# A change to a kernel

A Trainium2 kernel in Tile. Each change is traced through the code before it is run; then its result is given, and at the end why.

## The inputs

From the reference program:

~~~python
D_MODEL = 1024
BATCH = 1
SEQ = 1024
DEPTH = 1
DEC_BATCH = 1
DEC_SEQ = 512
PAST_LEN = 128
A_HEADS = 8
A_HEAD_DIM = 128
A_WIDTH = A_HEADS * A_HEAD_DIM
B_WIDTH = D_MODEL
CONV_WIDTH = 3
CHUNK = 64
EPS = 1e-6
F_MIN = 1e-20
SPLIT_WIDTHS = (A_WIDTH, A_WIDTH, A_WIDTH, A_WIDTH, A_WIDTH, B_WIDTH, B_WIDTH, B_WIDTH, B_WIDTH, D_MODEL, D_MODEL)
PROJ_WIDTH = sum(SPLIT_WIDTHS)
SPLIT_POINTS = tuple(sum(SPLIT_WIDTHS[:j + 1]) for j in range(len(SPLIT_WIDTHS) - 1))
kernel_name = "hgrn2_shortconv_gated_hybrid_encoder"
_drawn_inputs = setup_inputs
def setup_inputs(seed: int = 0) -> dict:
    key = jax.random.key(seed)
    ks = jax.random.split(key, 14)
    f32 = jnp.float32
    nrm = jax.random.normal
    return {
        "x_prompt": nrm(ks[0], (BATCH, SEQ, D_MODEL), f32),
        "x_sample": nrm(ks[1], (DEC_BATCH, DEC_SEQ, D_MODEL), f32),
        "norm_g": 1.0 + 0.05 * nrm(ks[2], (DEPTH, D_MODEL), f32),
        "w_in": nrm(ks[3], (DEPTH, D_MODEL, PROJ_WIDTH), f32) * (D_MODEL ** -0.5),
        "lb_fwd": 1.0 + 0.1 * nrm(ks[4], (DEPTH, A_WIDTH), f32),
        "lb_bwd": 1.0 + 0.1 * nrm(ks[5], (DEPTH, A_WIDTH), f32),
        "hnorm_g": 1.0 + 0.05 * nrm(ks[6], (DEPTH, A_WIDTH), f32),
        "conv_w": nrm(ks[7], (DEPTH, CONV_WIDTH, B_WIDTH), f32) * (CONV_WIDTH ** -0.5),
        "conv_b": 0.02 * nrm(ks[8], (DEPTH, B_WIDTH), f32),
        "w_a": nrm(ks[9], (DEPTH, A_WIDTH, D_MODEL), f32) * (A_WIDTH ** -0.5),
        "w_b": nrm(ks[10], (DEPTH, B_WIDTH, D_MODEL), f32) * (B_WIDTH ** -0.5),
        "w_o": nrm(ks[11], (DEPTH, D_MODEL, D_MODEL), f32) * (D_MODEL ** -0.5),
        "final_g": 1.0 + 0.05 * nrm(ks[12], (D_MODEL,), f32),
    }
def setup_inputs(seed=0):
    import zlib
    import numpy as np
    out = dict(_drawn_inputs(seed))
    spreads = {}
    factors = {'hnorm_g': 3.718, 'conv_b': 8.0}
    for name, (base, spread) in spreads.items():
        noise = np.random.default_rng([zlib.crc32(name.encode()), seed]).standard_normal(out[name].shape)
        drawn = base * np.exp(spread * noise) if base else spread * noise
        out[name] = __import__('jax').numpy.asarray(drawn.astype(out[name].dtype))
    for name, factor in factors.items():
        out[name] = (out[name] * factor).astype(out[name].dtype)
    return out
~~~

## The kernel

This version passes the check below. Parts that the changes do not touch are left out, as marked.

~~~python
from contextlib import ExitStack
from functools import partial
import numpy as np
import concourse.bass as bass
import concourse.tile as tile
from concourse import mybir
from concourse._compat import with_exitstack
F32 = mybir.dt.float32
F32R = mybir.dt.float32r
U8 = mybir.dt.uint8
AF = mybir.ActivationFunctionType
ALU = mybir.AluOpType
PSUM = bass.MemoryType.PSUM
DRAM = bass.MemoryType.DRAM
P = 128
D = 1024
NH = 8
KT = 8
TB = 512
CPB = TB // P
Q32 = 32
EPS = 1e-6
F_MIN = 1e-20
SMALL = (1, 2, 4, 8, 16)
LEVELS = SMALL + (32, 64)
SPLIT = {n: i * NH for i, n in enumerate(("q", "ff", "fb", "i", "za", "cB", "cC", "cx", "zb", "ga", "gb"))}
WARM = 14
PASSES = ((0, 0), (0, 1), (1, 0))
def ap(t, start, dims):
    full = t[:]
    return bass.AP(full.tensor, full.offset + start, [list(full.ap[0]), *[list(d) for d in dims]])
@with_exitstack
def trunk_kernel(ctx: ExitStack, tc: tile.TileContext, xs, w, outs, masks_d, ident_d):
    nc = tc.nc
    V, A, G, T = nc.vector, nc.scalar, nc.gpsimd, nc.tensor
    load = store = nc.sync.dma_start
    const = ctx.enter_context(tc.tile_pool(name="const", bufs=1))
    dram = ctx.enter_context(tc.tile_pool(name="dram", bufs=1, space=DRAM))
# ... lines 39 to 41 left out
    ident = const.tile([P, P], F32, name="ident")
    neghalf = const.tile([P, CPB], F32, name="neghalf")
    V.memset(neghalf, -0.5)
    def split(hi, lo, src):
        A.activation(hi, src, AF.Copy)
        V.tensor_tensor(lo, src, hi.bitcast(F32), op=ALU.subtract)
    def load_split(wp, src, shape, bufs=5):
        raw = wp.tile([P, 1024], F32, name="w_raw", bufs=2)
        hl = [wp.tile([P, 1024], F32R, name=f"w_{s}", bufs=bufs) for s in "hl"]
        load(raw.rearrange("p (a b) -> p a b", a=shape[0]), src)
        split(*hl, raw)
        return [t.rearrange("p (a b) -> p a b", a=shape[0]) for t in hl]
    def block_weights(wp, mat, j, bufs=5):
        return load_split(wp, mat[:, j * P:(j + 1) * P].rearrange("(k p) c -> p k c", p=P), (KT, P), bufs)
    def wide_weights(wp, mat, col, bufs=5):
        return [load_split(wp, mat[k2 * 256:(k2 + 1) * 256, col:col + 512].rearrange("(k p) c -> p k c", p=P), (2, 512), bufs)
                for k2 in range(4)]
    def mm_tokens(out, lhs, parts):
        for k in range(KT):
            for n, (a, b) in enumerate(PASSES):
                T.matmul(out, lhs(k, a), parts[k // 2][b][:, k % 2, :],
                         start=k == 0 and n == 0, stop=k == KT - 1 and n == 2)
    def mm_channels(out, whl, rhs):
        for k in range(KT):
            for n, (a, b) in enumerate(PASSES):
                T.matmul(out, whl[a][:, k, :], rhs(k, b), start=k == 0 and n == 0, stop=k == KT - 1 and n == 2)
    def rsqrt(pool, t, name):
        r = pool.tile(list(t.shape), F32, name=f"rs_{name}")
        G.tensor_tensor(r, t, neghalf[:, :t.shape[-1]], op=ALU.pow)
        return r
    def x_tile(pool, i):
        y = pool.tile([P, D], F32, name="x_sb", bufs=5)
        load(y, x_tiles[i])
        return y
    def normed(pool, i, gain, ahead=()):
        y = ahead.pop(0) if ahead else x_tile(pool, i)
        ss = pool.tile([P, 1], F32, name="ss")
        A.activation(pool.tile([P, D], F32, name="junk", bufs=1), y, AF.Square, scale=D ** -0.5, accum_out=ss)
        V.tensor_scalar_add(ss, ss, EPS)
        r = rsqrt(pool, ss, "x")
        for c in range(0, D, 512):
            V.scalar_tensor_tensor(y[:, c:c + 512], y[:, c:c + 512], r, gain[:, c:c + 512], op0=ALU.mult, op1=ALU.mult)
        return y
    keep = ctx.enter_context(tc.tile_pool(name="keep", bufs=1, reuse_waits="tile"))
    def slot(pool, i):
        return [pool.tile([P, 4, TB], F32R, name=f"s{i}_{x}") for x in "hl"]
    hs_d = dram.tile([P, KT, TB], F32, name="hs_d")
    v_d = dram.tile([12, P, D], F32, name="v_d")
    zg_d = dram.tile([NH, P, 2 * TB], F32, name="zg_d")
    fkq_d = [dram.tile([NH, P, 5, TB], F32, name=f"fkq_d{t}") for t in range(2)]
    def by_block(name):
        p, q = dram.tile([KT, P, 2 * TB], F32, name=f"{name}_p"), dram.tile([KT, P, TB], F32, name=f"{name}_s")
        return [p, q], [p[:, :, 0:TB], p[:, :, TB:2 * TB], q]
    (cz_x, cz_d), (oz_x, oz_d), (pb_x, _), (m_x, _), (ga_x, ga_d), (gb_x, gb_d) = (
        by_block(n) for n in ("cz", "oz", "pb", "m", "sga", "sgb"))
    sg_d = {"ga": ga_d, "gb": gb_d}
    def gate_value(out, z, h):
        A.activation(out, z, AF.Sigmoid)
        V.scalar_tensor_tensor(out, z, hgc[:, h:h + 1], out, op0=ALU.mult, op1=ALU.mult)
    def forget(f, k, raw, d, h):
        A.activation(f, raw, AF.Sigmoid)
        A.activation(k, raw, AF.Sigmoid, scale=-1.0)
        V.tensor_scalar(f, f, omls[d][:, h:h + 1], lbs[d][:, h:h + 1], op0=ALU.mult, op1=ALU.add)
        V.tensor_scalar_max(f, f, F_MIN)
        V.tensor_scalar_mul(k, k, omls[d][:, h:h + 1])
    def conv(out, u, j):
        n = out.shape[-1]
        V.tensor_scalar(out, u[:, 1:1 + n], cw[:, 1, j:j + 1], cb[:, j:j + 1], op0=ALU.mult, op1=ALU.add)
        V.scalar_tensor_tensor(out, u[:, 0:n], cw[:, 0, j:j + 1], out, op0=ALU.mult, op1=ALU.add)
        V.scalar_tensor_tensor(out, u[:, 2:2 + n], cw[:, 2, j:j + 1], out, op0=ALU.mult, op1=ALU.add)
    outer, right, left, order_pe = (ExitStack() for _ in range(4))
    with ExitStack() as st:
        pool = lambda name, **k: st.enter_context(tc.tile_pool(name=name, **k))
        hp = pool("htp", bufs=1, reuse_waits="tile")
        B = {n: slot(keep if i < 2 else hp, i) for i, n in enumerate(("B11", "T2", "T3", "T1", "B21", "T4", "B22"))}
        vst, p0st = ExitStack(), ExitStack()
        wv, pv = (vst.enter_context(tc.tile_pool(name=n, bufs=1)) for n in ("wv", "pv"))
        psv = vst.enter_context(tc.tile_pool(name="psv", bufs=1, space=PSUM))
        p0 = p0st.enter_context(tc.tile_pool(name="p0", bufs=2, side="right"))
        B["B12"] = [pv.tile([P, 4, TB], F32R, name=f"B12_{s}") for s in "hl"]
        def transposed(y, half):
            tp = psv.tile([P, 4, P], F32, name="tp", bufs=4)
            for k in range(4):
                T.transpose(tp[:, k, :], y[:, (4 * half + k) * P:(4 * half + k + 1) * P], ident)
            return tp
        def pure(c):
            for t in range(2):
                y = normed(p0, t * CPB + c, gain, x_ahead)
                for half in range(2):
                    n, cols = f"B{half + 1}{t + 1}", slice(c * P, (c + 1) * P)
                    tp = transposed(y, half)
                    split(*(z[:, :, cols] for z in B[n]), tp)
        def mixed(k):
            t = wp.tile([P, 4, TB], F32, name="w2_raw", bufs=2)
            q = {n: t[:, i, :] for i, n in enumerate(("B11", "B12", "B21", "B22"))}
            for n in q:
                V.tensor_tensor(q[n], B[n][0][:, k, :].bitcast(F32), B[n][1][:, k, :].bitcast(F32), op=ALU.add)
            for n, x, y in (("B11", "B12", "B11"), ("B12", "B22", "B12"), ("B22", "B22", "B11"), ("B21", "B21", "B22")):
                V.tensor_tensor(q[n], q[x], q[y], op=ALU.subtract)
            for n, x in (("T2", "B22"), ("T3", "B12"), ("T1", "B11"), ("T4", "B21")):
                split(*(z[:, k, :] for z in B[n]), q[x])
        def value_weights(col):
            parts = []
            for k in range(0, KT, 2):
                hl = [wv.tile([P, 2, 256], F32R, name=f"v_{s}", bufs=7) for s in "hl"]
                raw = wv.tile([P, 2, 256], F32, name="v_raw", bufs=2)
                c0 = SPLIT["i"] * P + col
                load(raw, w["w_in"][k * P:(k + 2) * P, c0:c0 + 256].rearrange("(k p) c -> p k c", p=P))
                split(*hl, raw)
                parts += [[z[:, i, :] for z in hl] for i in range(2)]
            return parts
        def prompt_values(col, parts, c):
            for t in range(2):
                pp = psv.tile([P, 256], F32, name="pp", bufs=4)
                for k in range(KT):
                    for m, (a, b) in enumerate(PASSES):
                        T.matmul(pp, B[f"B{k // 4 + 1}{t + 1}"][a][:, k % 4, c * P:(c + 1) * P], parts[k][b],
                                 start=k == 0 and m == 0, stop=k == KT - 1 and m == 2)
                s = pv.tile([P, 256], F32, name="st", bufs=2)
                A.copy(s, pp)
                store(v_d[t * CPB + c, :, col:col + 256], s)
        gain = p0.tile([P, D], F32, name="gain", bufs=1)
# ... lines 164 to 166 left out
        idle = p0.tile([P, P], F32, name="idle", bufs=1)
        V.memset(idle, 0.0)
        for n in range(WARM):
            T.matmul(psv.tile([P, 4, P], F32, name="tp", bufs=4)[:, 0, :], idle, idle, start=True, stop=True)
# ... lines 171 to 179 left out
        for c in range(CPB):
            y = normed(p0, 8 + c, gain)
            for half in range(2):
                t = p0.tile([P, 4, P], F32, name="hs")
# ... lines 184 to 187 left out
        for name, src in (("lbb", "lb_bwd"), ("lbf", "lb_fwd")):
            raw = const.tile([P, NH], F32, name=f"raw_{name}")
            load(raw, w[src].rearrange("o (h p) -> p (o h)", p=P))
            e = const.tile([P, NH], F32, name=f"e_{name}")
            V.tensor_tensor(e, raw, raw, op=ALU.subtract)
            A.activation(e, e, AF.Exp)
            r = const.tile([P, NH], F32, name=f"r_{name}")
            V.reciprocal(r, e)
            V.tensor_tensor(r, e, r, op=ALU.mult)
            lb = const.tile([P, NH], F32, name=name)
            V.tensor_tensor(lb, r, r, op=ALU.subtract)
            oml = const.tile([P, NH], F32, name=f"om_{name}")
# ... lines 200 to 202 left out
        hgc = const.tile([P, NH], F32, name="hgc")
        load(hgc, w["hnorm_g"].rearrange("o (h p) -> p (o h)", p=P))
        cw = const.tile([P, 3, NH], F32, name="cw")
        load(cw, w["conv_w"].rearrange("o t (j p) -> p (o t) j", p=P))
        cb = const.tile([P, NH], F32, name="cb")
        load(cb, w["conv_b"].rearrange("o (j p) -> p (o j)", p=P))
        mk_f = const.tile([P, len(SMALL) * Q32], F32, name="mk_f")
        load(mk_f, masks_d)
        mk = const.tile([P, len(SMALL), Q32], U8, name="mk")
# ... lines 212 to 214 left out
        cs = right.enter_context(tc.tile_pool(name="cs", bufs=1, side="right", reuse_waits="tile"))
        wp = st.enter_context(tc.tile_pool(name="wpp", bufs=1, side="right", reuse_waits="tile"))
# ... lines 217 to 225 left out
        def project2(n1, n2, j):
            raw = wp.tile([P, 4, TB], F32, name="w2_raw", bufs=2).rearrange("p (m a) (k c) -> p m (a k) c", m=2, c=P)
# ... lines 228 to 231 left out
            S = cp.tile([P, 4, 4, P], F32, name="w2_S", bufs=1)
            s1, s2, s3, s4 = (S[:, i, :, :] for i in range(4))
            V.tensor_tensor(s1, a21, a22, op=ALU.add)
            V.tensor_tensor(s2, s1, a11, op=ALU.subtract)
            V.tensor_tensor(s3, a11, a21, op=ALU.subtract)
            V.tensor_tensor(s4, a12, s2, op=ALU.subtract)
            def prod(src, b):
                hl = [wp.tile([P, 4, P], F32R, name=f"w2_{s}", bufs=4) for s in "hl"]
                split(*hl, src)
                bank = ps.tile([P, TB], F32, name="pp", bufs=8)
                for k in range(4):
                    for i, (x, y) in enumerate(PASSES):
                        T.matmul(bank, hl[x][:, k, :], B[b][y][:, k, :], start=k == 0 and i == 0, stop=k == 3 and i == 2)
                return bank
            def plus(out, src, b, t):
                p = prod(src, b)
                V.tensor_tensor(out, p, t, op=ALU.add)
                return p
            c11, c12, c21, c22 = (cp.tile([P, TB], F32, name="tmp", bufs=8) for _ in range(4))
            A.copy(c11, prod(a11, "B11"))
            plus(c12, s2, "T2", c11)
            plus(c21, s3, "T3", c12)
            p5 = plus(c22, s1, "T1", c21)
            V.tensor_tensor(c12, p5, c12, op=ALU.add)
            plus(c11, a12, "B21", c11)
            plus(c21, a22, "T4", c21)
            plus(c12, s4, "B22", c12)
            return (c11, c21), (c12, c22)
        for j in range(NH):
            for t, (q, z) in enumerate(project2("q", "za", j)):
                s = cp.tile([P, TB], F32, name="sg", bufs=4)
                A.copy(s, q)
                store(fkq_d[t][j, :, 4, :], s)
                s = cp.tile([P, TB], F32, name="sg", bufs=4)
                gate_value(s, z, j)
                store(zg_d[j, :, t * TB:(t + 1) * TB], s)
            for t, pr in enumerate(project2("ff", "fb", j)):
                for d, z in zip((1, 0), pr):
                    f = cp.tile([P, TB], F32, name="sg", bufs=4)
                    k = cp.tile([P, TB], F32, name="sk", bufs=2)
                    forget(f, k, z, d, j)
                    store(fkq_d[t][j, :, d, :], f)
                    store(fkq_d[t][j, :, 2 + d, :], k)
            cu = cp.tile([P, 2 * TB + 2], F32, name="cu")
            V.memset(ap(cu, 0, [[2 * TB + 1, 2], [1, 1]]), 0.0)
            for t, (x, c) in enumerate(project2("cx", "cC", j)):
                V.tensor_tensor(cu[:, 1 + t * TB:1 + (t + 1) * TB], x, c, op=ALU.mult)
            cv = cp.tile([P, 2 * TB], F32, name="cv")
            conv(cv, cu, j)
            for t, (b, z) in enumerate(project2("cB", "zb", j)):
                o = cv[:, t * TB:(t + 1) * TB]
                V.tensor_tensor(o, b, o, op=ALU.mult)
                s = cp.tile([P, TB], F32, name="sg", bufs=4)
                A.activation(s, z, AF.Sigmoid)
                V.tensor_tensor(s, z, s, op=ALU.mult)
                V.tensor_tensor(o, o, s, op=ALU.mult)
                store(cz_d[t][j], o)
            if j == NH - 1:
                ahead = [cs.tile([P, TB], F32, name="sg", bufs=2) for _ in range(2)]
                ahead += [cs.tile([P, TB + 2], F32, name=n)[:, 0:TB] for n in ("cu", "cv")]
                for i, t in enumerate(ahead):
                    col = SPLIT[("q", "ff")[i // 2]] * P
                    load(t.rearrange("p (k c) -> p k c", c=P),
                         w["w_in"][i % 2 * 512:i % 2 * 512 + 512, col:col + P].rearrange("(k p) c -> p k c", p=P))
            for t, pr in enumerate(project2("ga", "gb", j)):
                for g, z in zip(("ga", "gb"), pr):
                    s = cp.tile([P, TB], F32, name="sg", bufs=4)
                    A.activation(s, z, AF.Sigmoid)
                    store(sg_d[g][t][j], s)
    opened = lambda stack, name, **k: stack.enter_context(tc.tile_pool(name=name, reuse_waits="tile", **k))
    with outer:
        cp = cs
        wp = opened(outer, "wps", bufs=1)
        ps_p = opened(outer, "psa", bufs=1, space=PSUM)
        gp = opened(left, "gs", bufs=1)
        ps = opened(left, "psg", bufs=1, space=PSUM)
        order_pe.enter_context(tc.manual_schedule(engines={T.engine}))
        def gtile(name, shape, bufs=1):
            return gp.tile([P, *shape], F32, name=name, bufs=bufs)
        def bank(name, bufs, shape=(CPB, P)):
            return ps.tile([P, *shape], F32, name=name, bufs=bufs)
        class Group:
            def __init__(self, h, blocks):
                self.h, self.tbs, self.n = h, blocks, len(blocks) * CPB
                self.done = []
        class Block:
            def __init__(self, group, b):
                self.g, self.b, self.tb = group, b, group.tbs[b]
                self.F, self.K, self.q = gtile("F", [2, TB], 3), gtile("K", [2, TB], 3), gtile("q", [TB], 3)
        def loaded(group, b):
            k = Block(group, b)
            src = fkq_d[k.tb][group.h]
            load(k.F, src[:, 0:2, :])
            load(k.K, src[:, 2:4, :])
            load(k.q, src[:, 4, :])
            return k
        def decays(k):
            F, K, q = k.F, k.K, k.q
            k.Q = Q = gtile("Q", [2, TB], 3)
            V.scalar_tensor_tensor(Q, ap(q, 0, [[0, 2], [1, TB]]), float(P) ** -0.5, F, op0=ALU.mult, op1=ALU.mult)
            k.kd = gtile("kd", [TB], 2)
            V.tensor_tensor(k.kd, K[:, 0, :], K[:, 1, :], op=ALU.add)
            Ts = [(F, TB)]
            while Ts[-1][1] > CPB:
                t, m = Ts[-1]
                tn = gtile(f"T{TB * 2 // m}", [2, m // 2], 1 if m // 2 > CPB else 4)
                G.tensor_tensor(tn, ap(t, 0, [[m, 2], [2, m // 2]]), ap(t, 1, [[m, 2], [2, m // 2]]), op=ALU.mult)
                Ts.append((tn, m // 2))
            k.total = Ts[-1][0]
            k.cats = []
            for hs, (t, m) in zip(LEVELS, Ts):
                nb = TB // (2 * hs)
                cat = gtile("cat", [2, TB], 8)
# ... lines 345 to 348 left out
                A.copy(ap(cat, TB, [[2 * hs, nb], [hs, 2], [1, hs]]), qall)
                V.tensor_tensor(kall, kall, ap(t, m + 1, [[2, nb], [-m - 1, 2], [0, hs]]), op=ALU.mult)
                V.tensor_tensor(qall, qall, ap(t, 1, [[2, nb], [m - 1, 2], [0, hs]]), op=ALU.mult)
        def score_products(k, levels):
            pairs = [(k.kd, k.q)] + [(c[:, 0, :], c[:, 1, :]) for c in k.cats[:6]]
            for li in levels:
                if li % 4 == 0:
                    k.sc.append(bank("sc", 2, (4, CPB, Q32)))
                kk, qq = pairs[li]
                for c in range(CPB):
                    for s in range(4):
                        o = c * P + s * Q32
                        t = c * P + (s ^ 1) * Q32 if li == 6 else o
                        T.matmul(k.sc[-1][s * Q32:(s + 1) * Q32, li % 4, c, :], kk[:, o:o + Q32], qq[:, t:t + Q32],
                                 start=True, stop=True)
        def near_scores(k):
            k.sc = []
            score_products(k, range(4))
            k.near = near = gtile("near", [CPB, Q32])
            A.activation(near, k.sc[0][:, 0, :, :], AF.Copy, scale=float(P) ** -0.5)
            for li in range(1, 4):
                pick(k, li)
        def pick(k, li):
            V.copy_predicated(k.near, mk[:, li - 1, :].unsqueeze(1).to_broadcast([P, CPB, Q32]),
                              k.sc[li // 4][:, li % 4, :, :])
        def scores(k):
            score_products(k, range(4, 7))
            for li in range(4, 6):
                pick(k, li)
            k.pt = pt = gtile("pt", [CPB, P], 3)
            for s in range(4):
                r, x = slice(s * Q32, (s + 1) * Q32), slice((s ^ 1) * Q32, ((s ^ 1) + 1) * Q32)
                A.copy(pt[r, :, x], k.sc[1][r, 2, :, :])
                A.copy(pt[r, :, r], k.near[r, :, :])
            far_scores(k)
        def far_scores(k):
            sc = bank("sc", 2, (CPB, 64))
            kk, qq = k.cats[6][:, 0, :], k.cats[6][:, 1, :]
            for c in range(CPB):
                for s in range(2):
                    o, t = c * P + s * 64, c * P + (1 - s) * 64
                    T.matmul(sc[s * 64:(s + 1) * 64, c, :], kk[:, o:o + 64], qq[:, t:t + 64], start=True, stop=True)
            for s in range(2):
                A.copy(k.pt[s * 64:(s + 1) * 64, :, (1 - s) * 64:(2 - s) * 64], sc[s * 64:(s + 1) * 64, :, :])
        def chunks_for(k, d):
            cs = [c for c in range(CPB) if (k.b * CPB + c < k.g.n - 1 if d else k.b * CPB + c > 0)]
            return cs, slice(cs[0], cs[-1] + 1)
        def transpose_keys(k):
            k.kT = []
            for d in (1, 0):
                cs, span = chunks_for(k, d)
                p = bank("u", 2)
                for c in cs:
                    T.transpose(p[:, c, :], k.K[:, d, c * P:(c + 1) * P], ident)
                kT = gtile("kT", [CPB, P], 2)
                A.copy(kT[:, span, :], p[:, span, :])
                k.kT.append(kT)
        def contributions(k):
            g = k.g
            if k.b == 0:
                g.us = gtile(f"us{g.n}", [2, g.n, P])
            for d, kT in zip((1, 0), k.kT):
                cs, span = chunks_for(k, d)
                p = bank("u", 2)
                for c in cs:
                    T.matmul(p[:, c, :], kT[:, c, :], g.v[:, k.b * CPB + c, :], start=True, stop=True)
                A.copy(g.us[:, d, k.b * CPB + span.start:k.b * CPB + span.stop, :], p[:, span, :])
            g.done.append(k)
        def states(g):
            us = g.us
            for d, cs in ((1, range(1, g.n - 1)), (0, range(g.n - 2, 0, -1))):
                for c in cs:
                    t = g.done[c // CPB].total[:, d, c % CPB:c % CPB + 1]
                    V.scalar_tensor_tensor(us[:, d, c, :], us[:, d, c + (1 - 2 * d), :], t, us[:, d, c, :],
                                           op0=ALU.mult, op1=ALU.add)
        def outputs(g, b):
            for k in g.done[b:b + 1]:
                p = bank("o", 1)
                for c in range(CPB):
                    n = k.b * CPB + c
                    cols = slice(c * P, (c + 1) * P)
                    mms = [(k.pt[:, c, :], g.v[:, n, :])]
                    if n > 0:
                        mms.append((k.Q[:, 1, cols], g.us[:, 1, n - 1, :]))
                    if n < g.n - 1:
                        mms.append((k.Q[:, 0, cols], g.us[:, 0, n + 1, :]))
                    for m, (l, r) in enumerate(mms):
                        T.matmul(p[:, c, :], l, r, start=m == 0, stop=m == len(mms) - 1)
                k.oz = oz = gtile("oz", [CPB, P], 3)
                ss = gtile("sso", [CPB], 2)
                for c in range(CPB):
                    A.activation(oz[:, c, :], p[:, c, :], AF.Square, accum_out=ss[:, c:c + 1])
                V.tensor_scalar(ss, ss, 1.0 / P, EPS, op0=ALU.mult, op1=ALU.add)
                r = rsqrt(gp, ss, "o")
                for c in range(CPB):
                    A.activation(oz[:, c, :], p[:, c, :], AF.Copy, scale=r[:, c:c + 1])
        def finish(g):
            for k in g.done:
                p = bank("u", 2)
                for c in range(CPB):
                    T.transpose(p[:, c, :], k.oz[:, c, :], ident)
                V.tensor_tensor(k.oz, p, g.zg[:, k.b * TB:(k.b + 1) * TB].rearrange("p (c t) -> p c t", c=CPB), op=ALU.mult)
                store(oz_d[k.tb][g.h], k.oz.rearrange("p c t -> p (c t)"))
        hT = [slot(keep, i) for i in range(2)]
        with tc.high_priority():
            for k in range(KT // 2):
                hl = [z[:, 2 * (k % 2):2 * (k % 2) + 2, :] for z in hT[k // 2]]
                raw = hl[1].bitcast(F32)
                load(raw, hs_d[:, 2 * k:2 * k + 2, :])
                split(*hl, raw)
        sample = {}
        def wide(half):
            def prepare():
                return wide_weights(wp, w["w_in"], SPLIT["i"] * P + half * 512, 4)
            def multiply(parts):
                for c in range(CPB):
                    pp = ps_p.tile([P, TB], F32, name="pp", bufs=3)
                    mm_tokens(pp, lambda k, a: hT[k // 4][a][:, k % 4, c * P:(c + 1) * P], parts)
                    s = cp.tile([P, TB], F32, name="sg", bufs=2)
                    A.copy(s, pp)
                    store(v_d[8 + c, :, half * 512:(half + 1) * 512], s)
            return prepare, multiply
        def narrow(name, h):
            def prepare():
                if h == 0 and name in ("q", "ff"):
                    hl = [wp.tile([P, 1024], F32R, name=f"w_{s}", bufs=4) for s in "hl"]
                    for i, t in enumerate(ahead[2 * int(name == "ff"):][:2]):
                        split(*(z[:, i * TB:(i + 1) * TB] for z in hl), t)
                    return [z.rearrange("p (k c) -> p k c", c=P) for z in hl]
                return block_weights(wp, w["w_in"], SPLIT[name] + h, 4)
            def multiply(whl):
                pp = ps_p.tile([P, TB], F32, name="pp", bufs=3)
                mm_channels(pp, whl, lambda k, b: hT[k // 4][b][:, k % 4, :])
                use(name, h, pp)
            return prepare, multiply
        def use(name, h, pp):
            if name == "q":
                g = Group(h, (2,))
                sample[h] = Block(g, 0)
                A.copy(sample[h].q, pp)
            elif name in ("ff", "fb"):
                d, k = int(name == "ff"), sample[h]
                forget(k.F[:, d, :], k.K[:, d, :], pp, d, h)
            elif name == "za":
                g = sample[h].g
                g.zg = gtile("zg", [TB], 2)
                gate_value(g.zg, pp, h)
            elif name == "cx":
                sample["cu"] = cu = cp.tile([P, TB + 2], F32, name="cu")
                V.memset(ap(cu, 0, [[TB + 1, 2], [1, 1]]), 0.0)
                A.copy(cu[:, 1:1 + TB], pp)
            elif name == "cC":
                cu = sample["cu"]
                V.tensor_tensor(cu[:, 1:1 + TB], pp, cu[:, 1:1 + TB], op=ALU.mult)
                sample["cv"] = cv = cp.tile([P, TB + 2], F32, name="cv")[:, 0:TB]
                conv(cv, cu, h)
            elif name == "cB":
                V.tensor_tensor(sample["cv"], pp, sample["cv"], op=ALU.mult)
            else:
                s = cp.tile([P, TB], F32, name="sg", bufs=2)
                A.activation(s, pp, AF.Sigmoid)
                if name == "zb":
                    cv = sample["cv"]
                    V.tensor_tensor(s, pp, s, op=ALU.mult)
                    V.tensor_tensor(cv, cv, s, op=ALU.mult)
                    store(cz_d[2][h], cv)
                else:
                    store(sg_d[name][2][h], s)
        later = [wide(1)] + [narrow(n, h) for h in range(NH) for n in ("cx", "cC", "cB", "zb", "gb")]
        later += [narrow("ga", h) for h in range(NH)]
# ... lines 519 to 523 left out
        AHEAD = 3
        def prepare(n):
            while todo and len(ready) < n:
                p, m = todo.pop(0)
                ready.append((m, p()))
        def unit():
            prepare(AHEAD + 1)
            if ready:
                m, x = ready.pop(0)
                m(x)
        def prompt_group(h):
            return Group(h, (0, 1))
        def values(g):
            g.v = gtile(f"v{g.n}", [g.n, P])
            src = v_d[0:8] if g.n == 8 else v_d[8:12]
            load(g.v, src[:, :, g.h * P:(g.h + 1) * P].rearrange("c p e -> p c e"))
        order = []
        groups = [prompt_group(h) for h in range(NH)]
        for h in range(NH):
            order += [(groups[h], 0), (groups[h], 1), (None, h)]
        with tc.high_priority():
            prepare(2)
        nxt = loaded(*order[0])
        unit()
        prev, to_output, to_finish = None, None, None
        for i in range(len(order) + 1):
            cur = None
            if i < len(order):
                cur = nxt if order[i][0] else sample[order[i][1]]
                if i + 1 < len(order) and order[i + 1][0]:
                    nxt = loaded(*order[i + 1])
            if prev:
                near_scores(prev)
                transpose_keys(prev)
            if cur:
                decays(cur)
                if cur.b == 0:
                    values(cur.g)
                    if cur.g.n == 8:
                        cur.g.zg = gtile("zgp", [2 * TB])
                        load(cur.g.zg, zg_d[cur.g.h])
            unit()
            if prev:
# ... lines 567 to 575 left out
            unit()
            to_finish, to_output = to_output, None
            if prev and len(prev.g.done) == len(prev.g.tbs):
                to_output = prev.g
                states(prev.g)
            prev = cur
        unit()
        outputs(to_output, 0)
        if to_finish:
            finish(to_finish)
        unit()
        finish(to_output)
        left.close()
        qp, io = opened(outer, "qp", bufs=1), opened(outer, "io", bufs=4)
        ps = opened(outer, "psc", bufs=1, space=PSUM)
        def operands(O, names, rows):
            def step(k):
                r = [(None, None)] * 2
                for half in range(2):
                    if half == 1 or any(n not in ("B21", "B22") for n in names):
                        t = io.tile([P, 2, TB], F32, name="io")
                        load(t.rearrange("p a b -> p (a b)"), rows(4 * half + k))
                        r[half] = t[:, 0, :], t[:, 1, :]
                (b11, b12), (b21, b22) = r
                def part(n, src):
                    if n in names:
                        split(*(z[:, k, :] for z in O[n]), src)
                def minus(out, x, y, *users):
                    if any(n in names for n in users):
                        V.tensor_tensor(out, x, y, op=ALU.subtract)
                part("B11", b11)
                part("B21", b21)
                part("B22", b22)
                minus(b11, b12, b11, "T1", "T2", "T4")
                part("T1", b11)
                minus(b12, b22, b12, "T3")
                part("T3", b12)
                minus(b22, b22, b11, "T2", "T4")
                part("T2", b22)
                minus(b21, b21, b22, "T4")
                part("T4", b21)
            return [partial(step, k) for k in range(4)]
        def act_parts(src, *slots):
            res = []
            for k in range(KT):
                hl = [z[:, k % 4, :] for z in slots[k // 4]]
                raw = hl[1].bitcast(F32)
                load(raw, src[k])
                split(*hl, raw)
                res.append(hl)
            return res
        def raw_block(src):
            raw = wp.tile([P, 1024], F32, name="w_raw", bufs=2)
            load(raw.rearrange("p (k c) -> p k c", c=P), src)
            return raw
        def products(O, srcs, use, early=False):
            raws = [raw_block(x) for x in srcs(0)]
            i = 0
            while raws:
                raws = two_blocks(O, *raws, partial(use, i), early, partial(srcs, i + 1))
                i += 1
        def two_blocks(O, a1, a2, use, early, later):
            S = wk.tile([P, 2, 1024], F32, name="S")
            halves = lambda t: (t[:, 0:TB], t[:, TB:2 * TB])
            (a11, a12), (a21, a22), (s1, s2), (s3, s4) = (halves(t) for t in (a1, a2, S[:, 0, :], S[:, 1, :]))
            def parts(src):
                hl = [wp.tile([P, 1024], F32R, name=f"w_{x}", bufs=4) for x in "hl"]
                split(*(z[:, 0:src.shape[-1]] for z in hl), src)
                return hl
            def prod(hl, half, n):
                bank = ps.tile([P, TB], F32, name="pw", bufs=4)
                for k in range(4):
                    for i, (x, y) in enumerate(PASSES):
                        c = half * TB + k * P
                        T.matmul(bank, hl[x][:, c:c + P], O[n][y][:, k, :], start=k == 0 and i == 0, stop=k == 3 and i == 2)
                return bank
            def plus(out, p, t):
                V.tensor_tensor(out, p, t, op=ALU.add)
            c11, c12, c21 = (wk.tile([P, TB], F32, name="c", bufs=6) for _ in range(3))
            first = parts(a1)
            A.copy(c11, prod(first, 0, "B11"))
            if early:
                use(0, 0, c11, prod(first, 1, "B21"))
            V.tensor_tensor(s1, a21, a22, op=ALU.add)
            V.tensor_tensor(s2, s1, a11, op=ALU.subtract)
            s12 = parts(S[:, 0, :])
            plus(c12, prod(s12, 1, "T2"), c11)
            V.tensor_tensor(s3, a11, a21, op=ALU.subtract)
            V.tensor_tensor(s4, a12, s2, op=ALU.subtract)
            s34, last = parts(S[:, 1, :]), parts(a22)
            raws = [raw_block(x) for x in later()]
            plus(c21, prod(s34, 0, "T3"), c12)
            p5 = prod(s12, 0, "T1")
            plus(c12, p5, c12)
            use(1, 1, c21, p5)
            if not early:
                use(0, 0, c11, prod(first, 1, "B21"))
            use(1, 0, c21, prod(last, 0, "T4"))
            use(0, 1, c12, prod(s34, 1, "B22"))
            return raws
        def plain(whl, act):
            pp = ps_p.tile([P, TB], F32, name="pp", bufs=3)
            mm_channels(pp, whl, lambda k, b: act[k][b])
            return pp
        def weights_ahead(name, steps):
            whl = [block_weights(wp, w[name], j, 4) for j in range(3)]
            yield None
            for j in range(NH):
                if j + 3 < NH:
                    whl.append(block_weights(wp, w[name], j + 3, 4))
                yield j, whl.pop(0)
                if j % 2 == 0 and steps:
                    steps.pop(0)()
        def branch_b_sample(blocks, act):
            for j, whl in blocks:
                s = io.tile([P, TB], F32, name="io")
                load(s, gb_x[1][j])
                V.tensor_tensor(s, plain(whl, act), s, op=ALU.mult)
                store(pb_x[1][j], s)
        def branch_b_prompt(O):
            s = {}
            def srcs(i):
                js = range(2 * i, min(2 * i + 2, NH))
                for j in js:
                    yield w["w_b"][:, j * P:(j + 1) * P].rearrange("(k p) c -> p k c", p=P)
                for j in js:
                    s[j] = io.tile([P, 2, TB], F32, name="io")
                    load(s[j].rearrange("p a b -> p (a b)"), gb_x[0][j])
            def use(i, m, t, c, more):
                m += 2 * i
                u = wk.tile([P, TB], F32, name="sum", bufs=2)
                V.tensor_tensor(u, more, c, op=ALU.add)
                V.tensor_tensor(s[m][:, t, :], u, s[m][:, t, :], op=ALU.mult)
                if m % 2 != t:
                    store(pb_x[0][m], s[m].rearrange("p a b -> p (a b)"))
            products(O, srcs, use)
        def branch_a(blocks, x, acts):
            n = len(acts)
            for j, whl in blocks:
                if n == 1:
                    both = io.tile([P, 2, TB], F32, name="io")
                    s, s2 = both[:, 0, :], both[:, 1, :]
                else:
                    s, s2 = (io.tile([P, n * TB], F32, name="io") for _ in range(2))
                load(s, ga_x[x][j])
                load(s2, pb_x[x][j])
                for t in range(n):
                    cols = slice(t * TB, (t + 1) * TB)
                    V.tensor_tensor(s[:, cols], plain(whl, acts[t]), s[:, cols], op=ALU.mult)
                V.tensor_tensor(s, s, s2, op=ALU.add)
                store(m_x[x][j], s)
        def output(O):
            xt, ss = {}, {}
            def srcs(i):
                ns = range(2 * i, min(2 * i + 2, 12))
                for n in ns:
                    yield (m_x[0] if n < 8 else m_x[1])[:, :, n % 8 * P:(n % 8 + 1) * P].rearrange("k p c -> p k c")
                for n in ns:
                    xt[n], ss[n] = io.tile([P, 2, TB], F32, name="io"), wk.tile([P, 2], F32, name="ssf", bufs=4)
                    load(xt[n].rearrange("p a b -> p (a b)"), x_tiles[n])
            def use(i, m, h, c, more):
                n = 2 * i + m
                x = xt[n][:, h, :]
                V.tensor_tensor(x, c, x, op=ALU.add)
                V.tensor_tensor(x, more, x, op=ALU.add)
                A.activation(ps.tile([P, TB], F32, name="junk"), x, AF.Square, scale=D ** -0.5, accum_out=ss[n][:, h:h + 1])
                if m != h:
                    V.tensor_scalar(ss[n][:, 0:1], ss[n][:, 0:1], ss[n][:, 1:2], EPS, op0=ALU.add, op1=ALU.add)
                    r = rsqrt(wk, ss[n][:, 0:1], "y")
                    for h in range(2):
                        x, cols = xt[n][:, h, :], slice(h * TB, (h + 1) * TB)
                        V.scalar_tensor_tensor(x, x, r, fg[:, cols], op0=ALU.mult, op1=ALU.mult)
                        store(o_tiles[n][:, cols], x)
            products(O, srcs, use, early=True)
        rows = lambda k: cz_x[0][k]
        O = {n: slot(qp, i) for i, n in ((2, "T1"), (3, "T2"), (4, "T4"))}
        act = act_parts(cz_x[1], slot(qp, 5), slot(qp, 6))
        steps = operands(O, tuple(O), rows)
        while todo or ready:
            unit()
            if steps:
                steps.pop(0)()
        order_pe.close()
        right.close()
        O |= {"B11": slot(keep, 0), "T3": slot(keep, 1)}
        blocks = weights_ahead("w_b", steps + operands(O, ("B11", "T3"), rows))
        next(blocks)
        branch_b_sample(blocks, act)
        O |= {"B21": slot(qp, 5), "B22": slot(qp, 6)}
        for step in operands(O, ("B21", "B22"), rows):
            step()
        stage = ExitStack()
        wk = opened(stage, "wk", bufs=1, side="right")
        branch_b_prompt(O)
        stage.close()
        xp = opened(stage, "xp", bufs=1, side="right")
        rows = lambda k: w["w_o"][k * P:(k + 1) * P, :]
        steps = []
        blocks = weights_ahead("w_a", steps)
        next(blocks)
        acts = [act_parts(oz_d[0], slot(keep, 0), slot(qp, 3)), act_parts(oz_d[1], slot(keep, 1), slot(qp, 2))]
        O = {"T4": slot(qp, 4), "T1": slot(qp, 5), "T2": slot(qp, 6)}
        steps += operands(O, tuple(O), rows)
        branch_a(blocks, 0, acts)
        steps = []
        blocks = weights_ahead("w_a", steps)
        next(blocks)
        acts = [act_parts(oz_d[2], slot(xp, 7), slot(xp, 8))]
        O |= {"B11": slot(keep, 0), "T3": slot(keep, 1), "B21": slot(qp, 3), "B22": slot(qp, 2)}
        steps += operands(O, ("B11", "T3", "B21", "B22"), rows)
        branch_a(blocks, 1, acts)
        stage.close()
        wk = opened(stage, "wk2", bufs=1, side="right")
        fg = wk.tile([P, D], F32, name="fg")
        load(fg, w["final_g"].to_broadcast([P, D]))
        output(O)
        stage.close()
def _masks():
    s, t = np.arange(P)[:, None] % Q32, np.arange(Q32)[None, :]
    return np.concatenate(
        [((s // (2 * h) == t // (2 * h)) & (s // h != t // h)).astype(np.float32) for h in SMALL], axis=1)
def kernel(**inputs):
    import concourse.bacc as bacc
    from concourse.bass_utils import run_bass_kernel_spmd
    nc = bacc.Bacc("TRN2", target_bir_lowering=False, num_devices=1)
    arrays, aps = {}, {}
    def put(name, a):
        a = np.ascontiguousarray(a)
        arrays[f"in_{name}"] = a
        aps[name] = nc.dram_tensor(f"in_{name}", a.shape, mybir.dt.from_np(a.dtype), kind="ExternalInput").ap()
    for name, a in inputs.items():
        a = np.asarray(a)
        if name in ("x_prompt", "x_sample", "w_in", "w_a", "w_b", "w_o"):
            a = a.reshape(a.shape[1:])
        elif name == "final_g":
            a = a.reshape(1, -1)
        put(name, a)
    put("masks", _masks())
    put("ident", np.eye(P, dtype=np.float32))
    outs = [nc.dram_tensor(f"out_{i}", s, F32, kind="ExternalOutput").ap() for i, s in enumerate(((1024, D), (512, D)))]
    with tile.TileContext(nc) as tc:
        trunk_kernel(tc, (aps["x_prompt"], aps["x_sample"]), aps, outs, aps["masks"], aps["ident"])
    r = run_bass_kernel_spmd(nc, [arrays], core_ids=[0])
    return tuple(r.results[0][f"out_{i}"].reshape(1, -1, D) for i in range(2))
~~~

## The check

Each version is built for the chip and then run in the instruction-level simulator with its race detector on. The run must end, and the outputs must be finite and agree with the reference within bounds. A version can fail by a data race, a semaphore race, a deadlock, NaN or inf, wrong values, a read of memory that it has not written, or a refusal by the build. The simulator fills memory that was never written with NaN and refuses most reads of bytes that still belong to an earlier tile. Tile gives a tile its slot at its first write; tiles of one tag take their slots in the order in which the code first writes them, while other ready work may be reordered; a deadlock over slots is found when the kernel is built.

## Change 1, to the kernel above

~~~diff
--- before.py
+++ after.py
@@ -628,11 +628,11 @@
             raw = wp.tile([P, 1024], F32, name="w_raw", bufs=2)
             load(raw.rearrange("p (k c) -> p k c", c=P), src)
             return raw
-        def products(O, srcs, use, early=False):
+        def products(O, srcs, use):
             raws = [raw_block(x) for x in srcs(0)]
             i = 0
             while raws:
-                raws = two_blocks(O, *raws, partial(use, i), early, partial(srcs, i + 1))
+                raws = two_blocks(O, *raws, partial(use, i), i > 0, partial(srcs, i + 1))
                 i += 1
         def two_blocks(O, a1, a2, use, early, later):
             S = wk.tile([P, 2, 1024], F32, name="S")
@@ -668,9 +668,9 @@
             p5 = prod(s12, 0, "T1")
             plus(c12, p5, c12)
             use(1, 1, c21, p5)
+            use(1, 0, c21, prod(last, 0, "T4"))
             if not early:
                 use(0, 0, c11, prod(first, 1, "B21"))
-            use(1, 0, c21, prod(last, 0, "T4"))
             use(0, 1, c12, prod(s34, 1, "B22"))
             return raws
         def plain(whl, act):
@@ -692,40 +692,54 @@
                 load(s, gb_x[1][j])
                 V.tensor_tensor(s, plain(whl, act), s, op=ALU.mult)
                 store(pb_x[1][j], s)
-        def branch_b_prompt(O):
+        def branch_prompt(name, O, finish_block):
             s = {}
             def srcs(i):
                 js = range(2 * i, min(2 * i + 2, NH))
                 for j in js:
-                    yield w["w_b"][:, j * P:(j + 1) * P].rearrange("(k p) c -> p k c", p=P)
+                    yield w[name][:, j * P:(j + 1) * P].rearrange("(k p) c -> p k c", p=P)
                 for j in js:
                     s[j] = io.tile([P, 2, TB], F32, name="io")
-                    load(s[j].rearrange("p a b -> p (a b)"), gb_x[0][j])
+                    load(s[j].rearrange("p a b -> p (a b)"), (gb_x if name == "w_b" else ga_x)[0][j])
             def use(i, m, t, c, more):
                 m += 2 * i
                 u = wk.tile([P, TB], F32, name="sum", bufs=2)
                 V.tensor_tensor(u, more, c, op=ALU.add)
-                V.tensor_tensor(s[m][:, t, :], u, s[m][:, t, :], op=ALU.mult)
-                if m % 2 != t:
-                    store(pb_x[0][m], s[m].rearrange("p a b -> p (a b)"))
+                finish_block(m, t, s[m], u)
             products(O, srcs, use)
-        def branch_a(blocks, x, acts):
-            n = len(acts)
+        def branch_b_prompt(O):
+            left_of = {}
+            def block(m, t, s, u):
+                V.tensor_tensor(s[:, t, :], u, s[:, t, :], op=ALU.mult)
+                left_of[m] = left_of.get(m, 0) + 1
+                if left_of[m] == 2:
+                    store(pb_x[0][m], s.rearrange("p a b -> p (a b)"))
+            branch_prompt("w_b", O, block)
+        def branch_a_prompt(O):
+            pb = {}
+            def block(m, t, s, u):
+                if m not in pb:
+                    pb[m] = io.tile([P, 2, TB], F32, name="io")
+                    load(pb[m].rearrange("p a b -> p (a b)"), pb_x[0][m])
+                    left_of[m] = 0
+                V.tensor_tensor(u, u, s[:, t, :], op=ALU.mult)
+                V.tensor_tensor(s[:, t, :], u, pb[m][:, t, :], op=ALU.add)
+                left_of[m] += 1
+                if left_of[m] == 2:
+                    store(m_x[0][m], s.rearrange("p a b -> p (a b)"))
+            left_of = {}
+            branch_prompt("w_a", O, block)
+        def branch_a_sample(blocks, act):
             for j, whl in blocks:
-                if n == 1:
-                    both = io.tile([P, 2, TB], F32, name="io")
-                    s, s2 = both[:, 0, :], both[:, 1, :]
-                else:
-                    s, s2 = (io.tile([P, n * TB], F32, name="io") for _ in range(2))
-                load(s, ga_x[x][j])
-                load(s2, pb_x[x][j])
-                for t in range(n):
-                    cols = slice(t * TB, (t + 1) * TB)
-                    V.tensor_tensor(s[:, cols], plain(whl, acts[t]), s[:, cols], op=ALU.mult)
+                both = io.tile([P, 2, TB], F32, name="io")
+                s, s2 = both[:, 0, :], both[:, 1, :]
+                load(s, ga_x[1][j])
+                load(s2, pb_x[1][j])
+                V.tensor_tensor(s, plain(whl, act), s, op=ALU.mult)
                 V.tensor_tensor(s, s, s2, op=ALU.add)
-                store(m_x[x][j], s)
+                store(m_x[1][j], s)
         def output(O):
-            xt, ss = {}, {}
+            xt, ss, halves = {}, {}, {}
             def srcs(i):
                 ns = range(2 * i, min(2 * i + 2, 12))
                 for n in ns:
@@ -739,57 +753,55 @@
                 V.tensor_tensor(x, c, x, op=ALU.add)
                 V.tensor_tensor(x, more, x, op=ALU.add)
                 A.activation(ps.tile([P, TB], F32, name="junk"), x, AF.Square, scale=D ** -0.5, accum_out=ss[n][:, h:h + 1])
-                if m != h:
+                halves[n] = halves.get(n, 0) + 1
+                if halves[n] == 2:
                     V.tensor_scalar(ss[n][:, 0:1], ss[n][:, 0:1], ss[n][:, 1:2], EPS, op0=ALU.add, op1=ALU.add)
                     r = rsqrt(wk, ss[n][:, 0:1], "y")
                     for h in range(2):
                         x, cols = xt[n][:, h, :], slice(h * TB, (h + 1) * TB)
                         V.scalar_tensor_tensor(x, x, r, fg[:, cols], op0=ALU.mult, op1=ALU.mult)
                         store(o_tiles[n][:, cols], x)
-            products(O, srcs, use, early=True)
+            products(O, srcs, use)
+        FIRST, LAST = ("B11", "T1", "T2", "T3", "T4"), ("B21", "B22")
+        wk = None
+        def first_operands(slots, rows):
+            O = dict(zip(FIRST, slots))
+            return O, operands(O, FIRST, rows)
+        def last_operands(O, slots, rows):
+            O |= dict(zip(LAST, slots))
+            for step in operands(O, LAST, rows):
+                step()
+        at = {i: (keep if i < 2 else qp, i) for i in range(7)}
+        take = lambda *ns: [slot(*at[n]) for n in ns]
         rows = lambda k: cz_x[0][k]
-        O = {n: slot(qp, i) for i, n in ((2, "T1"), (3, "T2"), (4, "T4"))}
-        act = act_parts(cz_x[1], slot(qp, 5), slot(qp, 6))
-        steps = operands(O, tuple(O), rows)
+        O, steps = first_operands(take(2, 3, 4, 5, 6), rows)
         while todo or ready:
             unit()
             if steps:
                 steps.pop(0)()
         order_pe.close()
         right.close()
-        O |= {"B11": slot(keep, 0), "T3": slot(keep, 1)}
-        blocks = weights_ahead("w_b", steps + operands(O, ("B11", "T3"), rows))
+        wk = opened(outer, "wk", bufs=1, side="right")
+        fg = wk.tile([P, D], F32, name="fg")
+        load(fg, w["final_g"].to_broadcast([P, D]))
+        last_operands(O, take(0, 1), rows)
+        branch_b_prompt(O)
+        rows = lambda k: oz_x[0][k]
+        act = act_parts(cz_x[1], *take(2, 4))
+        O, steps = first_operands(take(5, 3, 6, 0, 1), rows)
+        blocks = weights_ahead("w_b", steps)
         next(blocks)
         branch_b_sample(blocks, act)
-        O |= {"B21": slot(qp, 5), "B22": slot(qp, 6)}
-        for step in operands(O, ("B21", "B22"), rows):
-            step()
-        stage = ExitStack()
-        wk = opened(stage, "wk", bufs=1, side="right")
-        branch_b_prompt(O)
-        stage.close()
-        xp = opened(stage, "xp", bufs=1, side="right")
+        last_operands(O, take(2, 4), rows)
+        branch_a_prompt(O)
         rows = lambda k: w["w_o"][k * P:(k + 1) * P, :]
-        steps = []
+        act = act_parts(oz_x[1], *take(5, 6))
+        O, steps = first_operands(take(0, 1, 2, 3, 4), rows)
         blocks = weights_ahead("w_a", steps)
         next(blocks)
-        acts = [act_parts(oz_d[0], slot(keep, 0), slot(qp, 3)), act_parts(oz_d[1], slot(keep, 1), slot(qp, 2))]
-        O = {"T4": slot(qp, 4), "T1": slot(qp, 5), "T2": slot(qp, 6)}
-        steps += operands(O, tuple(O), rows)
-        branch_a(blocks, 0, acts)
-        steps = []
-        blocks = weights_ahead("w_a", steps)
-        next(blocks)
-        acts = [act_parts(oz_d[2], slot(xp, 7), slot(xp, 8))]
-        O |= {"B11": slot(keep, 0), "T3": slot(keep, 1), "B21": slot(qp, 3), "B22": slot(qp, 2)}
-        steps += operands(O, ("B11", "T3", "B21", "B22"), rows)
-        branch_a(blocks, 1, acts)
-        stage.close()
-        wk = opened(stage, "wk2", bufs=1, side="right")
-        fg = wk.tile([P, D], F32, name="fg")
-        load(fg, w["final_g"].to_broadcast([P, D]))
+        branch_a_sample(blocks, act)
+        last_operands(O, take(5, 6), rows)
         output(O)
-        stage.close()
 def _masks():
     s, t = np.arange(P)[:, None] % Q32, np.arange(Q32)[None, :]
     return np.concatenate(
~~~

### Trace

1. Hunks, in order.
 - `products` loses `early` and passes `i > 0`, which affects the order of `use` calls and the life of `pw` banks.
 - `two_blocks` moves `use(1, 0, c21, prod(last, 0, "T4"))` ahead of the non-early `use(0, 0, ...)`.
 - `branch_b_prompt` becomes `branch_prompt(name, O, finish_block)` plus a callback. Tags are `io` and `sum`; the store trigger is now a count.
 - `branch_a_prompt` is new. It adds an `io` tile `pb[m]` per block, reads `pb_x[0]` and `ga_x[0]`, and writes `m_x[0]`.
 - `branch_a_sample` is the old `n == 1` case.
 - `output` counts halves and drops `early=True`.
 - The driver lines reassign slots s0..s6, open `wk` once on `outer`, load `fg` early and drop `xp`.

2. Early flag and the moved call. Does any product change? Trip 0, not early: c11 = B11 product, c12 = c11 + T2 product, c21 = c12 + T3 product, p5 = T1 product, c12 += p5. The uses then run (1,1), (1,0), (0,0), (0,1). `use` only reads `c` and `more`, and in the branches it writes `u` and `s`, so c21 is intact for (1,0) and c11 for (0,0). Trip 1, early: (0,0) runs first, right after c11 is copied, and the rest follow. The pairs match the old ones. PSUM: `pw` 4, `junk` 1 and `pp` 3 make 8 banks. Each `pw` bank is consumed before a fifth later one is needed: p5 is read by `plus(c12, p5, c12)` and by use (1,1). This closes.

3. Store triggers. Non-early order gives m=1: t=1, then t=0; m=0: t=0, then t=1. The second visit for each m is the store in both orders, so `left_of[m] == 2` fires exactly once, after both halves. In `output`, `halves[n] == 2` comes after both `accum_out` columns are written. This closes.

4. Space. Old `xp` held two slots of 2 x 8 KiB = 32 KiB on the right. New `wk` holds S 8192, c 6 x 2048 = 12288, sum 4096 and fg 4096 = 28672 bytes, plus `ssf` and `rs_y`, which are a few bytes each padded. That stays below the 32768 that fitted on the same side above the same left pools. `qp` still has s2..s6 and `keep` s0, s1. The size is no concern.

5. Names. `wk = None` is later rebound in the same function, and `two_blocks` reads it at call time, after `opened(outer, "wk", ...)`. In `branch_a_prompt`, `left_of = {}` is assigned before `branch_prompt` runs `block`. `oz_x`, `ga_x` and `m_x` all come from `by_block`. `oz_x[0]` is the two-block DRAM tile whose halves are `oz_d[0]` and `oz_d[1]`, written by `finish`. Every name is bound.

6. Slots through the driver. First: B11 s2, T1 s3, T2 s4, T3 s5, T4 s6, then B21 s0 and B22 s1 after the hT readers in the `todo` loop. After `branch_b_prompt`: act takes s2, s4, and `take(5,3,6,0,1)` gives B11 s5, T1 s3, T2 s6, T3 s0, T4 s1. The four steps pop at j = 0, 2, 4, 6, so all run in `branch_b_sample`. B21, B22 then take s2, s4, after the last act reader at j = 7. Each new holder comes after the old one's last traced reader. No slot of s0..s6 is needed by its own successor.

7. `operands` with all of FIRST: b11, b12, b21, b22 are two `io` tiles per step, both loaded since T1 is in the names. The in-place subtractions keep the old order. With LAST only half 1 loads, and no `minus` runs because neither name is a listed user. This closes.

8. `io` in `branch_b_prompt`. The pool is `io = opened(outer, "io", bufs=4)`, and every tile carries the name `io`, so there are four slots. Trip 0: `srcs(0)` loads s[0], s[1]. `raws = [raw_block(x) for x in later()]` exhausts `srcs(1)` before the first `use`, loading s[2], s[3]. Four are live. Uses free s[0] and s[1], and trip 1 loads s[4], s[5] into them. Middle trip 2 likewise; trip 3 calls `srcs(4)` with an empty range and allocates none. Exactly four at the peak.

9. `io` in `branch_a_prompt`. The same `srcs` runs here, plus `pb[m] = io.tile([P, 2, TB], F32, name="io")` inside `block`. Is there a free slot? Trip 0, `early` = `0 > 0` = False, so no `use` runs before `later()`. First writes in code order are load s[0], load s[1], load s[2], load s[3]. Then `use(1, 1, c21, p5)` calls `block(1, 1, ...)`, which loads pb[1], the fifth tile.
 - s[0] is next read in `use(0, 0)` and `use(0, 1)`, and finally stored. Both need pb[0], written sixth, after pb[1].
 - s[1] is written by `V.tensor_tensor(s[:, t, :], u, pb[m][:, t, :], op=ALU.add)` with pb[1] itself, then stored.
 - s[2], s[3] are used only by trip 1's `use` calls. Their stores need pb[2] and pb[3], still later tiles of the tag.
 
 So none of the four holders can be released before pb[1] is written, and pb[1] cannot be written before one is released.

10. Could another order rescue it? Tiles of one tag get slots in code order of first write, so pb[1] cannot overtake s[2] or s[3]. The holders from earlier phases (`last_operands`, `branch_b_sample`) are finished and add no slots. The `bufs=4` of the pool is not overridden at this `tile` call. The cycle exists on every schedule.

11. Remaining places. `branch_a_sample` takes one `io` tile per j, and `output` takes two per trip with `srcs` one ahead, four at the peak. The final slots are act s5, s6, then B11 s0, T1 s1, T2 s2, T3 s3, T4 s4, with B21, B22 in s5, s6 after act; they are consistent. `fg` is loaded once, before `output`. No further fault appears. The left-out lines concern earlier phases and are not needed for the cycle.

12. Weighing. Only step 9 yields a fault, and it is certain: six `io` tiles are required at once where four slots exist. It should be met while slots are assigned, before any simulation, as a circular wait of the load of pb[1] on the release of s[0]..s[3]. It is not a shortage of bytes, since the pool itself fits. The forecast is a deadlock found by the build.

Verdict before the run: it deadlocks (chance of passing: 3 in 100).

### Result

The version deadlocked.

~~~text
DeadlockException: Deadlock detected!
Tile s5_l_18830 (needed by I-18833, InstDMACopy from kernel.py::623) is waiting for a slot of tag 's5_l' (without tag= or offset=, a tile's tag is its name) of pool 'qp' (bufs=1); all of that tag's slots are held by s5_l_17844.
Tile s6_l_18832 (needed by I-18845, InstDMACopy from kernel.py::623) is waiting for a slot of tag 's6_l' (without tag= or offset=, a tile's tag is its name) of pool 'qp' (bufs=1); all of that tag's slots are held by s6_l_17848.
Tile io_18331 (needed by I-18332, InstDMACopy from kernel.py::723) is waiting for a slot of tag 'io' (without tag= or offset=, a tile's tag is its name) of pool 'io' (bufs=4); all of that tag's slots are held by io_18237, io_18239, io_18297, io_18299.
Tile sum_18366 (needed by I-18367, InstTensorTensor from kernel.py::707) is waiting for a slot of tag 'sum' (without tag= or offset=, a tile's tag is its name) of pool 'wk' (bufs=2); all of that tag's slots are held by sum_18329, sum_18348.
Tile w_raw_18612 (needed by I-18613, InstDMACopy from kernel.py::629) is waiting for a slot of tag 'w_raw' (without tag= or offset=, a tile's tag is its name) of pool 'wps' (bufs=2); all of that tag's slots are held by w_raw_18463, w_raw_18610.
Tile pw_18503 (needed by I-18504, InstMatmult from kernel.py::650) is waiting for a slot of tag 'pw' (without tag= or offset=, a tile's tag is its name) of pool 'psc' (bufs=4); all of that tag's slots are held by pw_18353, pw_18372, pw_18412, pw_18483.
Tile w_h_18602 (needed by I-18604, InstActivation from kernel.py::46) is waiting for a slot of tag 'w_h' (without tag= or offset=, a tile's tag is its name) of pool 'wps' (bufs=4); all of that tag's slots are held by w_h_18453, w_h_18457, w_h_18543, w_h_18582.
If the tiles on a line above must be live at the same time, raise bufs= for their tag or give some of them another tag.
  line 828, in kernel: with tile.TileContext(nc) as tc:
~~~

## Trying a fix

Step 9 found this fault: `io_18331`, needed at line 723, is the fifth `io` tile, and the four holders named with `bufs=4` are `s[0]` to `s[3]`. The repair must place the `pb` operand outside tag `io`; a half block in `wk` costs only 2048 bytes.

~~~diff
--- before.py
+++ after.py
@@ -717,13 +717,10 @@
             branch_prompt("w_b", O, block)
         def branch_a_prompt(O):
-            pb = {}
             def block(m, t, s, u):
-                if m not in pb:
-                    pb[m] = io.tile([P, 2, TB], F32, name="io")
-                    load(pb[m].rearrange("p a b -> p (a b)"), pb_x[0][m])
-                    left_of[m] = 0
+                pb = wk.tile([P, TB], F32, name="pbh")
+                load(pb, pb_x[0][m, :, t * TB:(t + 1) * TB])
                 V.tensor_tensor(u, u, s[:, t, :], op=ALU.mult)
-                V.tensor_tensor(s[:, t, :], u, pb[m][:, t, :], op=ALU.add)
-                left_of[m] += 1
+                V.tensor_tensor(s[:, t, :], u, pb, op=ALU.add)
+                left_of[m] = left_of.get(m, 0) + 1
                 if left_of[m] == 2:
                     store(m_x[0][m], s.rearrange("p a b -> p (a b)"))
~~~

Tag `io` returns to four live tiles. Each `pbh` tile is consumed by the add in the same call, so its single slot frees before the next load must be written. `wk` grows from about 28.8 KB to 30.9 KB per partition, still below the 32768 bytes of the old `xp`. The remaining waits in the message look like followers of the `io` wait. A hidden fault in the later slot reuse or in the values is the main risk. Chance of passing: 88 in 100.

The patched version passed the check.

The run confirms that taking the `pb` operand out of tag `io` removes the deadlock, and that the other listed waits were followers, since none remains. It also shows that the later slot reuse and the values pass; the patched version was not run on a chip. The patch cures the fault for the check. It gives up the full-block `pb` load: with one `pbh` slot, each half's load waits for the previous add. The word "must" in the try is too strong: the message also names a larger `bufs=` for the tag.

## Why change 1 failed

The rule, from the stated check and the message: a tile waits for a slot of its tag, and slots go in code order of first write. A tile first written after a prefetch must therefore find a free slot, or one that some earlier holder can give up without waiting for it, directly or through another tile.

Before the change, the old `branch_a` needed at once only `s` and `s2` of one j, and `branch_b_prompt` added no further tile to the prefetched ones.

On a chip. The build stops while the instructions are being ordered, so no program exists and nothing reaches a chip.

The trace in hindsight. The forecast was right. Step 9 decided it, and step 10 ruled out another order.

Step 12 is false in "six `io` tiles are required at once" for the cycle of step 9. Trip 0 needs five: s[0] to s[3] and pb[1], since s[1] and pb[1] could be released before pb[0] is written. Six would first be reached in trip 1: s[2] to s[5], pb[2] and pb[3].

The pass of the patched version agrees with step 11 that no further fault stood behind this one. Step 9 rested on no left-out line.

To carry over. When a tile is added to a tag, for example in a callback that runs after the next trip's prefetch, list in code order of first write the tiles of that tag that still have a use ahead of them. If they fill its `bufs`, at least one of them must be able to finish without waiting for the new tile, directly or through another tile.
